# A change to a kernel

A Trainium2 kernel in raw Bass. Each change is traced through the code before it is run; then its result is given, and at the end why.

## The inputs

From the reference program:

~~~python
D_MODEL = 1024
BATCH = 1
SEQ = 512
DEPTH = 1
DEC_BATCH = 8
DEC_SEQ = 4
PAST_LEN = 1024
PAGE_SIZE = 128
NSA_HEADS = 16
NSA_GROUPS = 4
NSA_HPG = NSA_HEADS // NSA_GROUPS
NSA_DK = D_MODEL // NSA_HEADS
CMP_BLOCK = 32
CMP_STRIDE = 16
CMP_HID = 4 * NSA_DK
SEL_BLOCK = 64
N_SEL = 16
WINDOW = 512
FORCE_BONUS = 1e4
N_KV_SLOTS = 4
DIFF_HEADS = 8
DIFF_DD = D_MODEL // (2 * DIFF_HEADS)
DIFF_DV = 2 * DIFF_DD
D_FF = 4 * D_MODEL
NUM_BUCKETS = 32
MAX_DISTANCE = 128
Q_BLOCK = 128
EPS = 1e-6
NEG_INF = -1e30
TINY = 1e-30
SPLIT_SIZES = (NSA_HEADS * NSA_DK, 6 * NSA_GROUPS * NSA_DK, 3 * NSA_HEADS,
               2 * DIFF_HEADS * DIFF_DD, 2 * DIFF_HEADS * DIFF_DD, DIFF_HEADS * DIFF_DV,
               D_MODEL, D_MODEL)
SPLIT_POINTS = tuple(int(v) for v in np.cumsum(SPLIT_SIZES)[:-1])
N_IN = int(sum(SPLIT_SIZES))
kernel_name = "nsa_diffattn_gated_hybrid_step"
~~~

The reference program's inputs, by name, type and shape:

~~~text
x_prompt: float32 [1, 512, 1024]
x_sample: float32 [8, 4, 1024]
cache_nsa_kv: float32 [1, 80, 128, 4, 4, 64]
cache_diff_kv: float32 [1, 80, 128, 2, 8, 128]
cache_nsa_win: float32 [1, 8, 512, 2, 4, 64]
page_table: int32 [8, 8]
rel_bias_table: float32 [32, 24]
attn_norm: float32 [1, 1024]
w_in: float32 [1, 1024, 7728]
nsa_q_gain: float32 [1, 64]
nsa_k_gain: float32 [1, 64]
cmp_pe_k: float32 [1, 32, 64]
cmp_w1_k: float32 [1, 2048, 256]
cmp_w2_k: float32 [1, 256, 64]
cmp_pe_v: float32 [1, 32, 64]
cmp_w1_v: float32 [1, 2048, 256]
cmp_w2_v: float32 [1, 256, 64]
diff_q_gain: float32 [1, 64]
diff_k_gain: float32 [1, 64]
lambda_q1: float32 [1, 64]
lambda_k1: float32 [1, 64]
lambda_q2: float32 [1, 64]
lambda_k2: float32 [1, 64]
diff_subln: float32 [1, 128]
w_o: float32 [1, 1024, 1024]
mlp_norm: float32 [1, 1024]
w_up: float32 [1, 1024, 4096]
w_down: float32 [1, 4096, 1024]
~~~

## The kernel

This version passes the check below. Parts that the changes do not touch are left out, as marked.

~~~python
import math
from contextlib import ExitStack
import numpy as np
import concourse.bass as bass
from concourse import mybir
from concourse.alu_op_type import AluOpType as ALU
F32 = mybir.dt.float32
F32R = mybir.dt.float32r
I32 = mybir.dt.int32
ACT = mybir.ActivationFunctionType
AX = mybir.AxisListType
P = 128
D_MODEL = 1024
SEQ = 512
DEC_B, DEC_T = 8, 4
N_DEC = DEC_B * DEC_T
TOKENS = SEQ + N_DEC
# ... lines 18 to 20 left out
HEADS, GROUPS, DK = 16, 4, 64
HPG = HEADS // GROUPS
KVW = GROUPS * DK
CMP_BLOCK, CMP_STRIDE, CMP_HID = 32, 16, 256
# ... lines 25 to 27 left out
DHEADS, DD, DV = 8, 64, 128
D_FF = 4 * D_MODEL
BUCKETS, MAX_DIST = 32, 128
EPS = 1e-6
# ... lines 32 to 35 left out
KT = D_MODEL // P
QT = SEQ // P
TT = QT + 1
CW = 512
# ... lines 40 to 44 left out
    def __init__(self, eng, sem, base=0):
        self.eng, self.sem, self.base, self.n = eng, sem, base, 0
# ... lines 47 to 50 left out
class Space:
# ... lines 52 to 54 left out
    def sb(self, name, shape, dt=F32):
        return self.ctx.enter_context(self.nc.sbuf_tensor(f"{self.stage}_{name}", shape, dt))
    def ps(self, name, shape):
        return self.ctx.enter_context(self.nc.psum_tensor(f"{self.stage}_{name}", shape, F32))
    def sem(self, name):
        self.sems.append(self.nc.alloc_semaphore(f"{self.stage}_{name}"))
        return self.sems[-1]
# ... lines 62 to 68 left out
CHUNKS = (
# ... lines 70 to 77 left out
NC = len(CHUNKS)
# ... lines 79 to 81 left out
def bias_strips(d, first, n):
    t = d["kc_s"]
    return bass.AP(tensor=t.tensor, offset=t.offset + first * BROW + BTOP - 384, ap=[[BROW, n], [-1, P], [1, STRIP]])
def project(nc, d):
    with ExitStack() as ctx:
        s = Space(nc, ctx, "pj")
# ... lines 88 to 99 stand in the diff
        wg = s.sb("wg", [P, KT, 48])
        wgh = s.sb("wgh", [P, KT, 48], F32R)
        wgl = s.sb("wgl", [P, KT, 48], F32R)
        heads_gain = s.sb("heads_gain", [P, 4, DK])
        sq = s.sb("sq", [P, 2, CW])
        stat = s.sb("stat", [P, 2, 3, 8])
        y = s.sb("y", [P, 3, CW])
        tab = s.sb("tab", [BUCKETS + 1, 24])
        hot = s.sb("hot", [BUCKETS + 1, BROW])
        brow = s.sb("brow", [24, BROW])
        ps = s.ps("ps", [P, TT, CW])
        pt = s.ps("pt", [P, 2, CW])
# ... lines 112 to 124 stand in the diff
        squared, summed, rooted = s.sem("squared"), s.sem("summed"), s.sem("rooted")
        y_ready = s.sem("y_ready")
        stored = [s.sem(f"stored{k}") for k in range(3)]
# ... lines 128 to 133 stand in the diff
            k = (c * TT + (t + 1) % TT) % 3
            if c == NC:
                n = rows(t)
                return [(d["g"][t * P:t * P + n, :], y[0:n, k, 0:48])]
            if t < QT:
                out = d[name if name in ("q", "qd", "ga", "gb") else name + "_p"]
# ... lines 140 to 143 left out
            out = d[name][SEQ:TOKENS, :] if name in ("q", "qd", "ga", "gb") else d[name + "_s"]
            return [(out[:, at + P * j:at + P * (j + 1)], y[32 * j:32 * j + 32, k, 0:P]) for j in range(4)]
        stores = [0] * 3
        store_level = []
        for n, (c, t) in enumerate(units):
            stores[n % 3] += 16 * len(dests(c, t))
# ... lines 150 to 166 stand in the diff
            sp.wait_ge(bias_row, 4)
            sp.dma_start(bias_rows(d), brow[:]).then_inc(rows_out, 16)
            sp.dma_start(d["decb"], bass.AP(tensor=brow, offset=DEC_T - 1, ap=[[BROW, 24], [-1, DEC_T], [1, DECW]])
                         ).then_inc(bias_out, 16)
            n_normed = 0
# ... lines 172 to 177 stand in the diff
                    n_normed += 1
                    sp.wait_ge(y_ready, n_normed)
                else:
                    sp.wait_ge(bank_free[t], c + 2)
                for dst, src in dests(c, t):
                    sp.dma_start(dst, src).then_inc(stored[n % 3], 16)
# ... lines 184 to 213 stand in the diff
            split(1)
            act.wait_ge(rows_out, 16)
            for first, n in ((0, HEADS), (HEADS, DHEADS)):
# ... lines 217 to 222 stand in the diff
                cols = 48 if c == NC else (CW if t < QT else P)
                rws = rows(t) if c == NC else P
                if kind in ("query", "key", "key_value"):
                    a, b = (rws, cols) if kind != "key_value" else ((P, KVW) if t < QT else (64, P))
                    act.wait_ge(tile_done, n + 1)
                    if n_sq >= 2:
                        act.wait_ge(summed, 2 * (n_sq - 1))
                    nc.scalar.activation(sq[0:a, n_sq % 2, 0:b], ps[0:a, t, 0:b], ACT.Square).then_inc(squared, 1)
                    act.wait_ge(summed, 2 * n_sq + 2)
                    nc.scalar.activation(stat[0:a, n_sq % 2, 1, 0:b // DK], stat[0:a, n_sq % 2, 0, 0:b // DK],
                                         ACT.Sqrt).then_inc(rooted, 1)
                    n_sq += 1
                if kind == "gate":
                    act.wait_ge(tile_done, n + 1)
# ... lines 237 to 243 stand in the diff
        def _(dve):
            step = Chain(dve, dve_step)
            for t in range(TT):
                nc.vector.nop().then_inc(bank_free[t], 1)
# ... lines 248 to 274 stand in the diff
                                              ALU.mult)
            ins.then_inc(x_ready, 1)
# ... lines 277 to 282 stand in the diff
                                        ALU.subtract).then_inc(w_split, 1)
            split(1)
            dve.wait_ge(w_hi, 2)
            nc.vector.tensor_tensor(wgl[:], wg[:], wgh[:].bitcast(F32), ALU.subtract).then_inc(gates_split, 1)
            dve.wait_ge(heads_in, 64)
            for j in range(2):
                step(nc.vector.tensor_scalar(heads_gain[:, j, :], heads_gain[:, j, :], SCALE, None, ALU.mult))
            n_sq = 0
            for n, (c, t) in enumerate(units):
                kind = CHUNKS[c][1] if c < NC else "gate"
                cols = CW if t < QT else P
# ... lines 294 to 298 left out
                if kind in ("query", "key", "key_value"):
                    a, b = (P, cols) if kind != "key_value" else ((P, KVW) if t < QT else (64, P))
                    g = b // DK
                    m = n_sq % 2
                    dve.wait_ge(squared, n_sq + 1)
# ... lines 304 to 314 stand in the diff
                    row = {"q": 0, "qd": 1, "diff": 2, "nsa": 3, "win": 3}[CHUNKS[c][2]]
                    yv = y[0:a, k, 0:b].rearrange("p (g e) -> p g e", e=DK)
                    nc.vector.tensor_tensor(yv, ps[0:a, t, 0:b].rearrange("p (g e) -> p g e", e=DK),
# ... lines 318 to 356 stand in the diff
                        n = P if width == CW else width
# ... lines 358 to 363 stand in the diff
                        xk = slice(P * t, P * (t + 1))
                        pe.matmul(ps[:, t, 0:width], xh[:, k, xk], hi(k), start=k == 0, stop=False)
# ... lines 366 to 380 stand in the diff
    exact = BUCKETS // 2
    if dist < exact:
        return dist
    return min(exact + int(math.log(dist / exact) / math.log(MAX_DIST / exact) * (BUCKETS - exact)), BUCKETS - 1)
def bucket_hot():
# ... lines 386 to 392 left out
JP = CMP_STRIDE // 2
CHUNKS_PER_PAGE = PAGE // CMP_STRIDE
XW = GROUPS * P + 2
def compress(nc, d):
    with ExitStack() as ctx:
        s = Space(nc, ctx, "cm")
        raw = s.sb("raw", [P, 2, CMP_STRIDE, 2 * KVW])
        laid = s.sb("laid", [P, 2, GROUPS, CMP_STRIDE * DK])
        xh = s.sb("xh", [P, JP, XW], F32R)
        xl = s.sb("xl", [P, JP, XW], F32R)
# ... lines 403 to 409 left out
        ident = s.sb("ident", [P, P])
        gain = s.sb("gain", [P, DK])
        table = s.sb("table", [1, DEC_B * N_PAGES], I32)
        sq = s.sb("sq", [P, KVW])
        stat = s.sb("stat", [P, 3, GROUPS])
        out = s.sb("out", [P, 2, KVW])
        pt = s.ps("pt", [P, 4, CW])
        ph = s.ps("ph", [P, 2, CW])
        pc = s.ps("pc", [P, 2, CW])
# ... lines 419 to 423 left out
        turned, x_hi, x_lo = s.sem("turned"), s.sem("x_hi"), s.sem("x_lo")
        hid_mm, hid_ready, row_mm = s.sem("hid_mm"), s.sem("hid_ready"), s.sem("row_mm")
        squared, summed, rooted, step_sem, out_ready = (
            s.sem(n) for n in ("squared", "summed", "rooted", "dve_step", "out_ready"))
        stored = [s.sem(f"stored{k}") for k in range(2)]
        block = ctx.enter_context(nc.Block())
# ... lines 430 to 435 left out
        @block.sync
        def _(sp):
            sp.dma_start(table[:], d["page_table"]).then_inc(table_in, 16)
            sp.dma_start(ident[:], d["ident"]).then_inc(consts_in, 16)
            sp.dma_start(gain[:], spread(d["nsa_k_gain"], P)).then_inc(consts_in, 16)
            for k, x in enumerate("kv"):
                sp.dma_start(w2[:, k, :, :], d[f"cmp_w2_{x}"].rearrange("(h p) n -> p h n", p=P)).then_inc(consts_in, 16)
                with nc.allow_non_contiguous_dma("the position embedding, by contraction row"):
# ... lines 444 to 451 left out
            def load(pair, u):
                if pair >= 2:
                    sp.wait_ge(laid_out, 2 * (pair - 1))
                for b in range(2):
                    for pg in range(N_PAGES):
# ... lines 457 to 459 left out
                        sp.dma_start(raw[at:at + CHUNKS_PER_PAGE, u, :, :],
# ... lines 461 to 463 left out
            for pair in range(DEC_B // 2):
# ... lines 465 to 468 left out
                elif pair + 2 == DEC_B // 2:
                    sp.wait_ge(laid_out, 2 * (pair + 1))
                    sp.dma_start(raw[0:CHP, 0, :, :], nsa_p_chunks[:, :, 0:2 * KVW]).then_inc(raw_in[0], 16)
# ... lines 472 to 480 left out
        @block.scalar
        def _(act):
            for k in range(2):
                act.wait_ge(w1_in[k], 16)
                nc.scalar.activation(w1h[:, k, :, :], raw_w1[k], ACT.Copy).then_inc(w1_hi, 1)
            act.wait_ge(pe_ready, 1)
            act.wait_ge(pads, 2)
            def high_parts(n, r, jh):
                for g in range(GROUPS):
                    m = GROUPS * jh + g
                    act.wait_ge(turned, T_UNIT * n + m + 1)
                    if m == 0:
                        act.wait_ge(hid_mm, 2 * n + 1)
                    nc.scalar.activation(xh[:, 4 * jh:4 * jh + 4, r * g:r * (g + 1)],
                                         pt[:, m % 4, 0:4 * r].rearrange("p (j c) -> p j c", j=4), ACT.Copy).then_inc(x_hi, 1)
            def gelu(n, k, r):
                for ht in range(2):
                    act.wait_ge(hid_mm, 2 * n + ht + 2)
                    nc.scalar.activation(hid[:, k, ht, 0:4 * r], ph[:, ht, 0:4 * r], ACT.Gelu_apprx_tanh,
                                         bias=pe_h[:, 2 * k + ht:2 * k + ht + 1]).then_inc(hid_ready, 1)
            def norm(n, kn, r):
                act.wait_ge(row_mm, n + 1)
                nc.scalar.activation(sq[0:r, :], pc[0:r, 0, 0:KVW], ACT.Square).then_inc(squared, 1)
                act.wait_ge(summed, 2 * kn + 2)
                nc.scalar.activation(stat[0:r, 1, :], stat[0:r, 0, :], ACT.Sqrt).then_inc(rooted, 1)
            def run(units, key_no):
                for n, u, k, r in units:
                    high_parts(n, r, 0)
                    if k == 1:
                        norm(n - 1, key_no(u), r)
                    high_parts(n, r, 1)
                    gelu(n, k, r)
            with act.Fori(0, 2) as i:
                run(loop_units(i), lambda u: 2 * i + u)
            run(PROMPT, lambda u: DEC_B // 2)
        @block.vector
        def _(dve):
# ... lines 518 to 521 left out
            nc.vector.memset(xh[:, :, GROUPS * P:XW].bitcast(F32), 0.0).then_inc(pads, 1)
            nc.vector.memset(xl[:, :, GROUPS * P:XW].bitcast(F32), 0.0).then_inc(pads, 1)
            for k in range(2):
                dve.wait_ge(w1_hi, k + 1)
                nc.vector.tensor_tensor(w1l[:, k, :, :], raw_w1[k], w1h[:, k, :, :].bitcast(F32),
                                        ALU.subtract).then_inc(w1_lo, 1)
# ... lines 528 to 532 left out
            def lay_out(n, u, k, r, level):
                if k == 0:
                    dve.wait_ge(raw_in[u], level)
                nc.vector.tensor_copy(laid[0:r, k, :, :].rearrange("p g (j e) -> p g j e", e=DK),
                                      raw[0:r, u, :, KVW * k:KVW * (k + 1)].rearrange("p j (g e) -> p g j e", e=DK)
                                      ).then_inc(laid_out, 1)
            def low_parts(n, r, jh):
                for g in range(GROUPS):
                    m = GROUPS * jh + g
                    dve.wait_ge(x_hi, T_UNIT * n + m + 1)
                    view = (slice(None), slice(4 * jh, 4 * jh + 4), slice(r * g, r * (g + 1)))
                    nc.vector.tensor_tensor(xl[view], pt[:, m % 4, 0:4 * r].rearrange("p (j c) -> p j c", j=4),
                                            xh[view].bitcast(F32), ALU.subtract).then_inc(x_lo, 1)
            def rows(n, k, kn, r, step):
                dve.wait_ge(row_mm, n + 1)
                dve.wait_ge(stored[k], 16 * kn + 16)
                if k == 1:
                    nc.vector.tensor_copy(out[0:r, 1, :], pc[0:r, 1, 0:KVW]).then_inc(out_ready, 1)
                    return
                dve.wait_ge(squared, kn + 1)
                nc.vector.tensor_reduce(stat[0:r, 0, :], sq[0:r, :].rearrange("p (g e) -> p g e", e=DK),
                                        AX.X, ALU.add).then_inc(summed, 1)
                dve.wait_ge(summed, 2 * kn + 1)
                nc.vector.tensor_scalar(stat[0:r, 0, :], stat[0:r, 0, :], 1.0 / DK, EPS, ALU.mult, ALU.add).then_inc(summed, 1)
                dve.wait_ge(rooted, kn + 1)
                step(nc.vector.reciprocal(stat[0:r, 2, :], stat[0:r, 1, :]))
                view = out[0:r, 0, :].rearrange("p (g e) -> p g e", e=DK)
                step(nc.vector.tensor_tensor(view, pc[0:r, 0, 0:KVW].rearrange("p (g e) -> p g e", e=DK),
                                             stat[0:r, 2, :].unsqueeze(2).to_broadcast([r, GROUPS, DK]), ALU.mult))
                nc.vector.tensor_tensor(view, view, gain[0:r, :].unsqueeze(1).to_broadcast([r, GROUPS, DK]),
                                        ALU.mult).then_inc(out_ready, 1)
            def run(units, key_no, step, level):
                for j, (n, u, k, r) in enumerate(units):
                    lay_out(n, u, k, r, level)
                    low_parts(n, r, 0)
                    if j:
                        rows(n - 1, 1 - k, kn, r, step)
                    kn = key_no(u)
                    low_parts(n, r, 1)
                rows(n, k, kn, r, step)
# ... lines 573 to 576 left out
        @block.tensor
        def _(pe):
# ... lines 579 to 587 left out
            for x in range(4):
                ins = pe.matmul(ph[:, 0, x:x + 1], pe_row[0:1, P * x:P * (x + 1)], ident[0:1, 0:1], start=True, stop=True)
# ... lines 590 to 592 left out
            def turn(n, u, k, r, jh):
                for g in range(GROUPS):
# ... lines 595 to 597 left out
                    for j in range(4):
                        jp = 4 * jh + j
                        ins = pe.transpose(pt[:, m % 4, r * j:r * (j + 1)],
                                           laid[0:r, k, g, P * jp:P * (jp + 1)],
                                           ident[0:r, 0:r])
                    ins.then_inc(turned, 1)
            def hidden(n, k, r):
                for ht in range(2):
                    col = slice(P * ht, P * (ht + 1))
                    for jp in range(JP):
                        if ht == 0 and jp % 4 == 0:
                            pe.wait_ge(x_lo, T_UNIT * n + GROUPS * (jp // 4 + 1) + 1)
                        for half in range(2):
                            mh, ml = xh[:, jp, half:half + 4 * r], xl[:, jp, half:half + 4 * r]
# ... lines 612 to 643 left out
def lambda_steps(nc, dve, act_exp_done, lam, lv, step, ready):
# ... lines 645 to 647 left out
    nc.vector.tensor_reduce(lam[:, 1:3], lv[:, 0:2, :], AX.X, ALU.add).then_inc(ready, 1)
# ... lines 649 to 651 left out
def prompt_attention(nc, d):
    with ExitStack() as ctx:
# ... lines 654 to 671 left out
        sc = s.sb("sc", [P, 4, 2, SEQ])
# ... lines 673 to 681 left out
        ssum = s.sb("ssum", [P, QT * DHEADS])
        ident = s.sb("ident", [P, P])
        lam = s.sb("lam", [P, 4])
        lv = s.sb("lv", [P, 4, DD])
        gain = s.sb("gain", [P, DV])
# ... lines 687 to 696 left out
        combined, step_sem, lam_dot, lam_exp = s.sem("combined"), s.sem("dve_step"), s.sem("lam_dot"), s.sem("lam_exp")
# ... lines 698 to 700 left out
        block = ctx.enter_context(nc.Block())
# ... lines 702 to 737 left out
        def _(sp):
            sp.dma_start(ident[:], d["ident"]).then_inc(consts_in, 16)
            for j, name in enumerate(("lambda_q1", "lambda_k1", "lambda_q2", "lambda_k2")):
                sp.dma_start(lv[:, j, :], spread(d[name], P)).then_inc(consts_in, 16)
            sp.dma_start(gain[:], spread(d["diff_subln"], P)).then_inc(consts_in, 16)
            def tok(ap):
                return ap.rearrange("(t p) c -> p t c", p=P)
            def load_group(g, u):
                q_cols, cols = bass.ds(g * HPG * DK, HPG * DK), lambda slot: bass.ds(g * DK + slot * KVW, DK)
# ... lines 747 to 754 left out
                for dst, src in pairs:
                    sp.dma_start(dst, src).then_inc(g_in[u], 16)
            def load_head(h, u):
                cols = lambda slot: bass.ds(h * P + slot * 1024, P)
                for dst, src in ((dq[:, u, :, :], tok(d["qd"][0:SEQ, cols(0)])), (dk[:, u, :, :], tok(d["diff_p"][:, cols(0)])),
                                 (dv[:, u, :, :], tok(d["diff_p"][:, cols(1)])),
                                 (dstrip[:, u, :], d["toep"][bass.ds(h + HEADS, 1), :, 0:SEQ].rearrange("h p x -> (h p) x"))):
                    sp.dma_start(dst, src).then_inc(h_in[u], 16)
# ... lines 763 to 781 left out
        def _(pool):
            pool.wait_ge(combined, 2 * DM + 2)
            pool.dma_start(d["win_s"][:, 0:WINDOW - DEC_T, :], d["cache_win"][:, DEC_T:WINDOW, :]).then_inc(window_kept, 16)
            pool.wait_ge(combined, M_BASE + 2)
            step = Chain(pool, pool_step)
            for t in range(QT):
                step(nc.gpsimd.tensor_tensor(osq[:], ob[:, t, :, :], ob[:, t, :, :], ALU.mult))
                w = DV
                while w > 1:
                    w //= 2
                    step(nc.gpsimd.tensor_tensor(osq[:, :, 0:w], osq[:, :, 0:w], osq[:, :, w:2 * w], ALU.add))
                step(nc.gpsimd.tensor_scalar(ssum[:, DHEADS * t:DHEADS * (t + 1)], osq[:, :, 0], 1.0 / DV, EPS, ALU.mult, ALU.add))
                step(nc.gpsimd.tensor_tensor(ob[:, t, :, :], ob[:, t, :, :], gain[:].unsqueeze(1).to_broadcast([P, DHEADS, DV]),
                                             ALU.mult))
            nc.gpsimd.nop().then_inc(o_sq, 1)
            pool.wait_ge(window_kept, 16)
        @block.tensor
        def _(pe):
            pe.wait_ge(consts_in, 96)
            def turn_head(u, h, level, n):
                pe.wait_ge(h_in[u], level)
# ... lines 803 to 809 left out
            def turn_group(u, g, level, n, n_turned):
                pe.wait_ge(g_in[u], level)
# ... lines 812 to 822 left out
                pe.transpose(ps_t[:, 0, 0:CHP], kc[:, u, :, :].rearrange("p a e -> p (a e)"),
                             ident[0:CHP, 0:CHP]).then_inc(keys_mm, 1)
# ... lines 825 to 872 left out
        def _(act):
# ... lines 874 to 881 left out
            def copy(x, j, n):
# ... lines 883 to 885 left out
                nc.scalar.activation(p_t[0:r, j % 2, 0, 0:w], ps_t[0:r, 0, 0:w], ACT.Copy).then_inc(p_copied[0], 1)
# ... lines 887 to 893 left out
            with act.Fori(0, DHEADS // HEADS_AT_ONCE) as i:
                def next_head(j):
                    if j % DU == 0 and j // DU < HEADS_AT_ONCE:
                        act.wait_ge(keys_mm, 2 * HEADS_AT_ONCE * i + 2 * (j // DU) + 1)
                        nc.scalar.activation(q_t[:, 0, :], ps_s[:, 0, :], ACT.Copy).then_inc(q_copied, 1)
                run(HEAD_PASS, DU * HEADS_AT_ONCE * i, next_head)
            with act.Fori(0, GROUPS // 2) as i:
                def next_group(j):
                    if j in (0, NU):
                        for hp in range(2):
                            act.wait_ge(keys_mm, 10 * i + 2 * DHEADS + 5 * (j // NU) + 2 * hp + 1)
                            nc.scalar.activation(q_t[:, hp, :], ps_s[:, 2 * hp, :], ACT.Copy).then_inc(q_copied, 1)
                run(GROUP_PASS, N_BASE + 2 * NU * i, next_group)
            act.wait_ge(o_sq, 1)
            nc.scalar.activation(ssum[:], ssum[:], ACT.Sqrt).then_inc(o_root, 1)
        @block.vector
        def _(dve):
# ... lines 911 to 917 left out
            step = Chain(dve, step_sem)
# ... lines 919 to 924 left out
            def score(x, j, n):
# ... lines 926 to 928 left out
                for a in range(2):
                    nc.vector.tensor_tensor_reduce(out=sc[:, j % 4, a, 0:x.width], in0=ps_s[:, 2 * (j % 2) + a, 0:x.width],
                                                   in1=x.bias[a], scale=-1.0, scalar=x.clamp, op0=ALU.add, op1=ALU.min,
                                                   accum_out=nmax[:, j % 4, a:a + 1]).then_inc(scored, 1)
# ... lines 933 to 947 left out
            def combine_group(x, n, chain):
# ... lines 949 to 953 left out
                nc.vector.tensor_reduce(oa[:, u, t, P * hp:P * (hp + 1)].rearrange("p (h e) -> p h e", h=2),
                                        part[:, x.m % 2, :].rearrange("p (h b e) -> p h e b", h=2, e=DK),
                                        AX.X, ALU.add).then_inc(combined, 1)
# ... lines 957 to 1000 left out
            step = Chain(dve, step_sem, done)
# ... lines 1002 to 1026 left out
        half, dh = (r // 32) % 2, (r % 32) // DEC_T
# ... lines 1028 to 1036 left out
def decode_attention(nc, d):
    with ExitStack() as ctx:
# ... lines 1039 to 1077 left out
        ident = s.sb("ident", [P, P])
        lam = s.sb("lam", [P, 4])
        lv = part[:, 0:4 * DD].rearrange("p (v e) -> p v e", e=DD)
        gain = s.sb("gain", [P, DV])
# ... lines 1082 to 1103 left out
        step_sem, lam_dot, lam_exp = s.sem("dve_step"), s.sem("lam_dot"), s.sem("lam_exp")
        block = ctx.enter_context(nc.Block())
# ... lines 1106 to 1142 left out
        def _(sp):
# ... lines 1144 to 1208 left out
        def _(pool):
            with pool.Fori(0, PAIRS) as i:
                pool.wait_ge(nsa_out, i + 2)
                pool.sem_inc(begun_pool, 1)
                for b in range(2):
                    pool.dma_start(d["oa"][bass.ds(2 * DEC_T * i + SEQ + DEC_T * b, DEC_T), :].rearrange("t (h e) -> h t e", e=DK),
                                   o_n[ROWS * b:ROWS * (b + 1), :]).then_inc(nsa_stored, 16)
                pool.wait_ge(diff_out, i + 2)
                pool.sem_inc(begun_pool, 1)
                for b in range(2):
                    for half in range(2):
                        at = ROWS * b + 32 * half + 16 * half
                        pool.dma_start(d["ob"][bass.ds(2 * DEC_T * i + SEQ + DEC_T * b, DEC_T), 512 * half:512 * (half + 1)]
                                       .rearrange("t (h e) -> h t e", e=DV), o_d[at:at + 16, :]).then_inc(diff_stored, 16)
                pool.wait_ge(nsa_stored, 32 * i + 32)
                pool.sem_inc(o_n_free, 1)
                pool.wait_ge(diff_stored, 64 * i + 64)
                pool.sem_inc(o_d_free, 1)
            pool.wait_ge(nsa_stored, 32 * PAIRS)
            pool.wait_ge(diff_stored, 64 * PAIRS)
        @block.tensor
        def _(pe):
# ... lines 1231 to 1233 left out
            def turn(i, j):
                kind, k, m = STEPS[j]
                bank = ps_t[:, j % 3, :]
                if kind in ("sel", "win"):
                    src, arrived = (sel, sel_in) if kind == "sel" else (win, win_in)
# ... lines 1239 to 1243 left out
                elif kind in ("sel_n", "win_n", "dif_n"):
                    src = {"sel_n": sel_n, "win_n": win_n, "dif_n": dk_n}[kind]
# ... lines 1246 to 1263 left out
                elif kind == "p_sel" or kind == "p_win":
# ... lines 1265 to 1267 left out
                    for x in range(4):
                        cols = slice(P * (4 * k + x), P * (4 * k + x + 1))
# ... lines 1270 to 1343 left out
            with pe.Fori(0, PAIRS) as i:
# ... lines 1345 to 1347 left out
                for x in range(16):
                    src = qp if x < 8 else qd
# ... lines 1350 to 1367 left out
        def _(act):
            act.wait_ge(lam_dot, 1)
            nc.scalar.activation(lam[:, 1:3], lam[:, 1:3], ACT.Exp).then_inc(lam_exp, 1)
            with act.Fori(0, PAIRS) as i:
                def exp(kind, tile, level):
                    act.wait_ge(max_ready, 4 * i + level)
                    nc.scalar.activation(tile, tile, ACT.Exp, scale=-1.0, bias=nm[:, kind, 3:4],
                                         accum_out=rs[:, kind:kind + 1]).then_inc(probs, 1)
                for j in range(0, N, 2):
                    act.wait_ge(turned, N * i + j + 1 + TURN_CREDIT)
                    todo = pieces(j)
                    for x, (rows, cols) in enumerate(todo):
                        ins = nc.scalar.activation(slot[rows, j % 3, cols], ps_t[rows, j % 3, cols], ACT.Copy)
                    ins.then_inc(copied[0], 1)
                    if j == LAST[FEW] + 2:
                        exp(0, s_cmp[:], 1)
                        exp(2, s_win[:], 2)
                    if j == LAST[FEW] + 12:
                        exp(1, s_sel[:], 3)
                    if j == LAST[DIF1] + 2:
                        exp(3, s_dif[:], 4)
                act.wait_ge(o_sq, 2 * i + 2)
                nc.scalar.activation(rr[:, 7:8], rr[:, 6:7], ACT.Sqrt).then_inc(o_root, 1)
        @block.vector
        def _(dve):
# ... lines 1393 to 1398 left out
            step = Chain(dve, step_sem)
# ... lines 1400 to 1408 left out
            with dve.Fori(0, PAIRS) as i:
                chain = Chain(dve, step_sem, CHAIN * i + done)
                def lowest(kind, piece, out, in0, in1, last=None):
                    stand()
                    ins = nc.vector.tensor_tensor_reduce(out=out, in0=in0, in1=in1, scale=-1.0, scalar=3e38 if kind else 1e29,
                                                         op0=ALU.add, op1=ALU.min,
                                                         accum_out=nm[:, kind, piece:piece + 1])
# ... lines 1416 to 1421 left out
                def read(group):
                    dve.wait_ge(scores_mm, 6 * i + group + 1)
                    bank = ps_s[:, group % 2, :]
                    if group in (SEL0, SEL1):
                        cols = slice(CW * group, CW * (group + 1))
# ... lines 1427 to 1439 left out
                    else:
                        k = group - DIF0
                        cols = slice(CW * k, CW * (k + 1))
# ... lines 1443 to 1532 left out
FT = HALF // P
WS = 2048
PAIR = TOKENS // 2
def finish(nc, d):
    with ExitStack() as ctx:
# ... lines 1538 to 1545 left out
        wh = s.sb("wh", [P, 2, WS], F32R)
        wl = s.sb("wl", [P, 2, WS], F32R)
# ... lines 1548 to 1552 left out
        ident = s.sb("ident", [P, P])
        gain = s.sb("gain", [P, D_MODEL])
        ssum = s.sb("ssum", [P, TT])
        rstd = s.sb("rstd", [P, TT])
        ps = s.ps("ps", [P, 8, CW])
        h_in, consts_in = s.sem("h_in"), s.sem("consts_in")
        o_in = [s.sem(f"o_in{k}") for k in range(4)]
        w_in = [s.sem(f"w_in{k}") for k in range(2)]
        w_hi, w_split = s.sem("w_hi"), s.sem("w_split")
# ... lines 1562 to 1566 left out
        y_turned, y_ready, y_out = s.sem("y_turned"), s.sem("y_ready"), s.sem("y_out")
        step_sem, zeroed, y_zeroed, second_part = (s.sem(n) for n in ("dve_step", "zeroed", "y_zeroed", "second_part"))
        block = ctx.enter_context(nc.Block())
        rows = lambda t: P if t < QT else N_DEC
# ... lines 1571 to 1585 left out
        def _(sp):
            def load(n):
                if n >= 2:
                    sp.wait_ge(w_split, n - 1)
                src, k = piece(n)
                sp.dma_start(w[:, n % 2, :].rearrange("p (k c) -> p k c", k=k), src).then_inc(w_in[n % 2], 16)
            for u, (t, k) in enumerate(units):
                if u >= 4:
                    sp.wait_ge(turned, u - 3)
                cols = slice(CW * k, CW * (k + 1))
                for j, name in enumerate(("ga", "oa", "gb", "ob")):
                    sp.dma_start(places[u % 4][0:rows(t), j, :], d[name][P * t:P * t + rows(t), cols]).then_inc(o_in[u % 4], 16)
                if u == 0:
                    sp.dma_start(ident[:], d["ident"]).then_inc(consts_in, 16)
                    sp.dma_start(gain[:], spread(d["mlp_norm"], P)).then_inc(consts_in, 16)
                if u == 3:
                    load(0)
                    load(1)
            for t in range(TT):
                src = d["x_prompt"][P * t:P * (t + 1), :] if t < QT else d["x_sample"]
                sp.dma_start(h[0:rows(t), t, :], src).then_inc(h_in, 16)
            for n in range(2, N_ALL):
                load(n)
            for t in range(TT):
                sp.wait_ge(y_ready, t + 1)
                dst = d["y_prompt"][P * t:P * (t + 1), :] if t < QT else d["y_sample"]
                sp.dma_start(dst, h[0:rows(t), t, :]).then_inc(y_out, 16)
            sp.wait_ge(y_out, 16 * TT)
        @block.gpsimd
        def _(pool):
            for u, (t, k) in enumerate(units):
                b = places[u % 4][0:rows(t)]
                pool.wait_ge(o_in[u % 4], 64 * (u // 4 + 1))
                nc.gpsimd.tensor_tensor(b[:, 2, :], b[:, 2, :], b[:, 3, :], ALU.mult).then_inc(second_part, 1)
            pool.wait_ge(turned, len(units))
            nc.gpsimd.memset(yt[:], 0.0).then_inc(y_zeroed, 1)
            pool.wait_ge(w_hi, 5)
            nc.gpsimd.tensor_tensor(wl[:, 0, :], w[:, 0, :], wh[:, 0, :].bitcast(F32), ALU.subtract).then_inc(w_split, 1)
        @block.scalar
        def _(act):
# ... lines 1626 to 1634 left out
            def high_parts(u):
                t, k = units[u % len(units)]
                act.wait_ge(turned, u + 1)
                nc.scalar.activation(th[:, 4 * k:4 * k + 4, P * t:P * t + rows(t)],
                                     ps[:, 6 + u % 2, 0:4 * rows(t)].rearrange("p (k c) -> p k c", k=4),
                                     ACT.Copy).then_inc(t_hi, 1)
# ... lines 1641 to 1679 left out
        def _(dve):
            step = Chain(dve, step_sem)
# ... lines 1682 to 1775 left out
        def _(pe):
            pe.wait_ge(consts_in, 32)
            def turn(u):
# ... lines 1779 to 1783 left out
                src = places[u % 4] if u < len(units) else places[u % 2]
# ... lines 1785 to 1791 left out
            for n in range(NO):
                pe.wait_ge(w_split, n + 1)
                hi = wh[:, n % 2, :].rearrange("p (k c) -> p k c", k=KT)
                lo = wl[:, n % 2, :].rearrange("p (k c) -> p k c", k=KT)
# ... lines 1796 to 1817 left out
            for half in range(2):
                first = NO + 2 * NU * half
                with pe.Fori(0, NU // 2) as i:
                    for u in range(2):
                        at = NU * half + 2 * i + u
                        pe.wait_ge(w_split, first + 2 * i + u + 1)
                        hi = wh[:, u, :].rearrange("p (k c) -> p k c", k=KT)
                        lo = wl[:, u, :].rearrange("p (k c) -> p k c", k=KT)
# ... lines 1826 to 1830 left out
                with pe.Fori(0, NU // 2) as i:
                    for u in range(2):
# ... lines 1833 to 1835 left out
                        hi = wh[:, u, :].rearrange("p (k c) -> p k c", k=FT)
# ... lines 1837 to 1893 left out
    for name, shape, _ in OUTPUTS:
# ... lines 1895 to 1898 left out
~~~

## The check

Each version is built for the chip and then run in the instruction-level simulator with its race detector on. The run must end, and the outputs must be finite and agree with the reference within bounds. A version can fail by a data race, a semaphore race, a deadlock, NaN or inf, wrong values, a read of memory that it has not written, or a refusal by the build. The simulator fills memory that was never written with NaN and refuses most reads of bytes that still belong to an earlier tile.

## Change 1, to the kernel above

~~~diff
--- before.py
+++ after.py
@@ -88,12 +88,13 @@
         x = s.sb("x", [P, TT, D_MODEL])
         xh = s.sb("xh", [P, KT, SEQ], F32R)
         xl = s.sb("xl", [P, KT, SEQ], F32R)
-        xf = s.sb("xf", [P, 2, CW])
+        squares = s.sb("squares", [P, D_MODEL])
         xsam = s.sb("xsam", [P, KT, N_DEC])
         ident = s.sb("ident", [P, P])
         gain = s.sb("gain", [P, KT])
         ssum = s.sb("ssum", [P, TT])
         rstd = s.sb("rstd", [P, TT])
+        rsq = s.sb("rsq", [P, TT])
         w = s.sb("w", [P, 2, KT, CW])
         wh = s.sb("wh", [P, 2, KT, CW], F32R)
         wl = s.sb("wl", [P, 2, KT, CW], F32R)
@@ -112,13 +113,14 @@
         ssum_set = s.sem("ssum_set")
         gains_in, table_in, heads_in = s.sem("gains_in"), s.sem("table_in"), s.sem("heads_in")
         x_in = [s.sem(f"x_in{t}") for t in range(TT)]
-        x_sq, x_rstd, x_scaled = s.sem("x_sq"), s.sem("x_rstd"), s.sem("x_scaled")
-        x_turned, x_copied, x_hi, x_ready = s.sem("x_turned"), s.sem("x_copied"), s.sem("x_hi"), s.sem("x_ready")
+        x_sq, x_rstd = s.sem("x_sq"), s.sem("x_rstd")
+        x_turned, x_hi, x_ready = s.sem("x_turned"), s.sem("x_hi"), s.sem("x_ready")
         mask_row, bias_mm, bias_row, bias_out = s.sem("mask_row"), s.sem("bias_mm"), s.sem("bias_row"), s.sem("bias_out")
         rows_out = s.sem("rows_out")
         w_in = [s.sem(f"w_in{u}") for u in range(2)]
         wg_in = s.sem("wg_in")
         w_hi, w_split = s.sem("w_hi"), s.sem("w_split")
+        first_in = [s.sem(f"first_in{h}") for h in range(2)]
         first_hi, first_split, gates_split = s.sem("first_hi"), s.sem("first_split"), s.sem("gates_split")
         tile_done = s.sem("tile_done")
         bank_free = [s.sem(f"bank_free{t}") for t in range(TT)]
@@ -128,6 +130,7 @@
         dve_step, act_step = s.sem("dve_step"), s.sem("act_step")
         block = ctx.enter_context(nc.Block())
         rows = lambda t: P if t < QT else N_DEC
+        KH = KT // 2
         units = [(c, t) for c in range(NC + 1) for t in (QT, *range(QT))]
         def dests(c, t):
             name, at = (CHUNKS[c][2], CHUNKS[c][3]) if c < NC else ("g", 0)
@@ -150,17 +153,20 @@
             store_level.append(stores[n % 3])
         @block.sync
         def _(sp):
-            for t in range(TT):
-                src = d["x_prompt"][t * P:(t + 1) * P, :] if t < QT else d["x_sample"]
-                sp.dma_start(x[0:rows(t), t, :], src).then_inc(x_in[t], 16)
+            for t in range(QT):
+                sp.dma_start(x[:, t, :], d["x_prompt"][t * P:(t + 1) * P, :]).then_inc(x_in[t], 16)
             sp.dma_start(ident[:], d["ident"]).then_inc(gains_in, 16)
             with nc.allow_non_contiguous_dma("a column of gains"):
                 sp.dma_start(gain[:], d["attn_norm"].rearrange("(k p) -> p k", p=P)).then_inc(gains_in, 16)
+            w_view = d["w_in"].rearrange("(k p) n -> p k n", p=P)
+            for half in range(2):
+                k = slice(KH * half, KH * (half + 1))
+                sp.dma_start(w[:, 0, k, :], w_view[:, k, CHUNKS[0][0]:CHUNKS[0][0] + CW]).then_inc(first_in[half], 16)
+            for j in range(4):
+                sp.dma_start(x[32 * j:32 * j + 32, QT, :], d["x_sample"]).then_inc(x_in[QT], 16)
             sp.dma_start(tab[0:BUCKETS, :], d["rel_bias_table"]).then_inc(table_in, 16)
             sp.dma_start(hot[:], d["bucket_hot"]).then_inc(table_in, 16)
-            w_view = d["w_in"].rearrange("(k p) n -> p k n", p=P)
-            for c in range(2):
-                sp.dma_start(w[:, c, :, :], w_view[:, :, CHUNKS[c][0]:CHUNKS[c][0] + CW]).then_inc(w_in[c], 16)
+            sp.dma_start(w[:, 1, :, :], w_view[:, :, CHUNKS[1][0]:CHUNKS[1][0] + CW]).then_inc(w_in[1], 16)
             for j, name in enumerate(("nsa_q_gain", "diff_q_gain", "diff_k_gain", "nsa_k_gain")):
                 sp.dma_start(heads_gain[:, j, :], spread(d[name], P)).then_inc(heads_in, 16)
             sp.dma_start(wg[:], w_view[:, :, G_N:G_N + 48]).then_inc(wg_in, 16)
@@ -172,6 +178,8 @@
             for n, (c, t) in enumerate(units):
                 if t == QT and c + 2 < NC:
                     sp.wait_ge(tile_done, TT * c + 1)
+                    if c == 0:
+                        sp.wait_ge(first_split, 2)
                     at = CHUNKS[c + 2][0]
                     sp.dma_start(w[:, c % 2, :, :], w_view[:, :, at:at + CW]).then_inc(w_in[c % 2], 16)
                 if c < NC and CHUNKS[c][1] in ("query", "key", "key_value"):
@@ -184,30 +192,32 @@
             sp.wait_ge(bias_out, 16 * 3)
             for k in range(3):
                 sp.wait_ge(stored[k], stores[k])
-        def x_tile(sc, t):
-            return x[0:rows(t), t, :]
         @block.scalar
         def _(act):
-            act.wait_ge(ssum_set, 1)
-            for t in range(TT):
-                act.wait_ge(x_in[t], 16)
+            def square(t):
+                act.wait_ge(x_in[t], 16 if t < QT else 64)
                 if t:
                     act.wait_ge(x_sq, t)
-                nc.scalar.activation(xf[0:rows(t), :, :].rearrange("p a b -> p (a b)"), x[0:rows(t), t, :], ACT.Square,
-                                     accum_out=ssum[0:rows(t), t:t + 1]).then_inc(x_sq, 1)
+                nc.scalar.activation(squares[:], x[:, t, :], ACT.Square, accum_out=ssum[:, t:t + 1]).then_inc(x_sq, 1)
+            def high_parts(k):
+                act.wait_ge(x_turned, k + 1)
+                nc.scalar.activation(xh[:, k, :], pt[:, k % 2, :], ACT.Copy, scale=gain[:, k:k + 1]).then_inc(x_hi, 1)
+            act.wait_ge(ssum_set, 1)
+            square(0)
+            square(1)
+            act.wait_ge(gains_in, 16 * 2)
+            for k in range(KT):
+                high_parts(k)
+            for t in range(2, TT):
+                square(t)
+            for half in range(2):
+                k = slice(KH * half, KH * (half + 1))
+                act.wait_ge(first_in[half], 16)
+                nc.scalar.activation(wh[:, 0, k, :], w[:, 0, k, :], ACT.Copy).then_inc(first_hi, 1)
             act.wait_ge(x_rstd, 1)
             nc.scalar.activation(rstd[:], ssum[:], ACT.Sqrt).then_inc(x_sq, 1)
-            act.wait_ge(x_rstd, 2)
-            for t in range(2, TT):
-                nc.scalar.activation(x[0:rows(t), t, :], x[0:rows(t), t, :], ACT.Copy,
-                                     scale=rstd[0:rows(t), t:t + 1]).then_inc(x_scaled, 1)
-            act.wait_ge(w_in[0], 16)
-            nc.scalar.activation(wh[:, 0, :, :], w[:, 0, :, :], ACT.Copy).then_inc(first_hi, 1)
-            for k in range(KT):
-                act.wait_ge(x_copied, k + 1)
-                nc.scalar.activation(xh[:, k, :], xf[:, k % 2, :], ACT.Copy).then_inc(x_hi, 1)
             def split(c):
-                act.wait_ge(w_in[c % 2], 16 * (c // 2 + 1))
+                act.wait_ge(w_in[c % 2], 16 * (c // 2 + (1 if c % 2 else 0)))
                 if c >= 2:
                     act.wait_ge(tile_done, TT * (c - 1))
                 nc.scalar.activation(wh[:, c % 2, :, :], w[:, c % 2, :, :], ACT.Copy).then_inc(w_hi, 1)
@@ -217,6 +227,7 @@
                 act.dma_start(d["toep"][first:first + n, :, :], bias_strips(d, first, n)).then_inc(bias_out, 16)
             act.wait_ge(wg_in, 16)
             nc.scalar.activation(wgh[:], wg[:], ACT.Copy).then_inc(w_hi, 1)
+            act.wait_ge(x_rstd, 2)
             n_sq = 0
             for n, (c, t) in enumerate(units):
                 kind = CHUNKS[c][1] if c < NC else "gate"
@@ -237,7 +248,7 @@
                     if n >= 3:
                         act.wait_ge(stored[n % 3], store_level[n - 3])
                     nc.scalar.activation(y[0:rws, n % 3, 0:cols], ps[0:rws, t, 0:cols],
-                                         ACT.Sigmoid).then_inc(bank_free[t], 1)
+                                         ACT.Sigmoid, scale=rstd[0:rws, t:t + 1]).then_inc(bank_free[t], 1)
                 if t == QT - 1 and c + 2 < NC:
                     split(c + 2)
         @block.vector
@@ -248,27 +259,11 @@
             nc.vector.nop().then_inc(w_split, 1)
             nc.vector.memset(ssum[:], 1.0).then_inc(ssum_set, 1)
             nc.vector.memset(tab[BUCKETS:BUCKETS + 1, :], NEG).then_inc(mask_row, 1)
-            dve.wait_ge(x_sq, TT)
-            nc.vector.tensor_scalar(ssum[:], ssum[:], 1.0 / D_MODEL, EPS, ALU.mult, ALU.add).then_inc(x_rstd, 1)
-            dve.wait_ge(x_sq, TT + 1)
-            nc.vector.reciprocal(rstd[:], rstd[:]).then_inc(x_rstd, 1)
-            dve.wait_ge(x_rstd, 2)
-            for t in range(2):
-                nc.vector.tensor_scalar(x[:, t, :], x[:, t, :], rstd[:, t:t + 1], None, ALU.mult).then_inc(x_scaled, 1)
             dve.wait_ge(gains_in, 16 * 2)
-            def gained(k):
-                dve.wait_ge(x_turned, k + 1)
-                if k >= 2:
-                    dve.wait_ge(x_ready, k - 1)
-                nc.vector.tensor_scalar(xf[:, k % 2, :], pt[:, k % 2, :], gain[:, k:k + 1], None,
-                                        ALU.mult).then_inc(x_copied, 1)
-            gained(0)
             for k in range(KT):
-                if k + 1 < KT:
-                    gained(k + 1)
                 dve.wait_ge(x_hi, k + 1)
-                nc.vector.tensor_tensor(xl[:, k, :], xf[:, k % 2, :], xh[:, k, :].bitcast(F32),
-                                        ALU.subtract).then_inc(x_ready, 1)
+                nc.vector.scalar_tensor_tensor(out=xl[:, k, :], in0=pt[:, k % 2, :], scalar=gain[:, k:k + 1],
+                                               in1=xh[:, k, :].bitcast(F32), op0=ALU.mult, op1=ALU.subtract).then_inc(x_ready, 1)
             dve.wait_ge(x_turned, KT + 1)
             for k in range(KT):
                 ins = nc.vector.tensor_scalar(xsam[:, k, :], pt[:, 0, N_DEC * k:N_DEC * (k + 1)], gain[:, k:k + 1], None,
@@ -277,6 +272,18 @@
             for j in range(4):
                 dve.wait_ge(bias_mm, j + 1)
                 nc.vector.tensor_copy(brow[:, 389 * j:389 * (j + 1)], ps[0:24, j, 0:389]).then_inc(bias_row, 1)
+            dve.wait_ge(x_sq, TT)
+            nc.vector.tensor_scalar(ssum[:], ssum[:], 1.0 / D_MODEL, EPS, ALU.mult, ALU.add).then_inc(x_rstd, 1)
+            for half in range(2):
+                k = slice(KH * half, KH * (half + 1))
+                dve.wait_ge(first_hi, half + 1)
+                nc.vector.tensor_tensor(wl[:, 0, k, :], w[:, 0, k, :], wh[:, 0, k, :].bitcast(F32),
+                                        ALU.subtract).then_inc(first_split, 1)
+            dve.wait_ge(x_sq, TT + 1)
+            nc.vector.reciprocal(rstd[:], rstd[:]).then_inc(x_rstd, 1)
+            dve.wait_ge(x_rstd, 2)
+            step(nc.vector.tensor_tensor(rsq[:], rstd[:], rstd[:], ALU.mult))
+            step(nc.vector.tensor_scalar(rsq[:], rsq[:], 1.0 / DK, None, ALU.mult))
             def split(c):
                 dve.wait_ge(w_hi, c + 1 if c >= 2 else 1)
                 nc.vector.tensor_tensor(wl[:, c % 2, :, :], w[:, c % 2, :, :], wh[:, c % 2, :, :].bitcast(F32),
@@ -304,11 +311,12 @@
                     nc.vector.tensor_reduce(stat[0:a, m, 0, 0:g], sq[0:a, m, 0:b].rearrange("p (g e) -> p g e", e=DK),
                                             AX.X, ALU.add).then_inc(summed, 1)
                     dve.wait_ge(summed, 2 * n_sq + 1)
-                    nc.vector.tensor_scalar(stat[0:a, m, 0, 0:g], stat[0:a, m, 0, 0:g], 1.0 / DK, EPS,
+                    nc.vector.tensor_scalar(stat[0:a, m, 0, 0:g], stat[0:a, m, 0, 0:g], rsq[0:a, t:t + 1], EPS,
                                             ALU.mult, ALU.add).then_inc(summed, 1)
                     if kind == "key_value":
                         raw = (slice(0, P), slice(KVW, CW)) if t < QT else (slice(64, P), slice(0, P))
-                        nc.vector.tensor_copy(y[raw[0], k, raw[1]], ps[raw[0], t, raw[1]]).then_inc(dve_step, 1)
+                        nc.vector.tensor_scalar(y[raw[0], k, raw[1]], ps[raw[0], t, raw[1]], rstd[raw[0], t:t + 1], None,
+                                                ALU.mult).then_inc(dve_step, 1)
                         step.n += 1
                     dve.wait_ge(rooted, n_sq + 1)
                     step(nc.vector.reciprocal(stat[0:a, m, 2, 0:g], stat[0:a, m, 1, 0:g]))
@@ -318,39 +326,38 @@
                                                    stat[0:a, m, 2, 0:g].unsqueeze(2).to_broadcast([a, g, DK]),
                                             ALU.mult).then_inc(bank_free[t], 1)
                     dve.wait_ge(bank_free[t], c + 2)
-                    nc.vector.tensor_tensor(yv, yv, heads_gain[0:a, row:row + 1, :].to_broadcast([a, g, DK]),
-                                            ALU.mult).then_inc(y_ready, 1)
+                    nc.vector.scalar_tensor_tensor(out=yv, in0=yv, scalar=rstd[0:a, t:t + 1],
+                                                   in1=heads_gain[0:a, row:row + 1, :].to_broadcast([a, g, DK]),
+                                                   op0=ALU.mult, op1=ALU.mult).then_inc(y_ready, 1)
                     n_sq += 1
                 elif kind == "plain":
-                    nc.vector.tensor_copy(y[:, k, 0:cols], ps[:, t, 0:cols]).then_inc(bank_free[t], 1)
+                    nc.vector.tensor_scalar(y[:, k, 0:cols], ps[:, t, 0:cols], rstd[:, t:t + 1], None,
+                                            ALU.mult).then_inc(bank_free[t], 1)
                 if t == QT - 1 and c + 2 < NC:
                     split(c + 2)
-        @block.gpsimd
-        def _(pool):
-            pool.wait_ge(first_hi, 1)
-            nc.gpsimd.tensor_tensor(wl[:, 0, :, :], w[:, 0, :, :], wh[:, 0, :, :].bitcast(F32), ALU.subtract).then_inc(first_split, 1)
         @block.tensor
         def _(pe):
+            pe.wait_ge(gains_in, 16 * 2)
+            for t in range(QT):
+                pe.wait_ge(x_in[t], 16)
+            for k in range(KT):
+                if k >= 2:
+                    pe.wait_ge(x_ready, k - 1)
+                for t in range(QT):
+                    ins = pe.transpose(pt[:, k % 2, P * t:P * (t + 1)], x[:, t, P * k:P * (k + 1)], ident[:])
+                ins.then_inc(x_turned, 1)
+            pe.wait_ge(x_in[QT], 64)
+            pe.wait_ge(x_ready, KT - 1)
+            for k in range(KT):
+                ins = pe.transpose(pt[:, 0, N_DEC * k:N_DEC * (k + 1)], x[0:N_DEC, QT, P * k:P * (k + 1)],
+                                   ident[0:N_DEC, 0:N_DEC])
+            ins.then_inc(x_turned, 1)
             pe.wait_ge(table_in, 32)
             pe.wait_ge(mask_row, 1)
             for j in range(4):
                 pe.matmul(ps[0:24, j, 0:389], tab[:], hot[:, 389 * j:389 * (j + 1)], start=True, stop=True).then_inc(bias_mm, 1)
-            pe.wait_ge(gains_in, 16 * 2)
-            pe.wait_ge(x_scaled, TT)
-            for k in range(KT):
-                if k >= 2:
-                    pe.wait_ge(x_copied, k - 1)
-                for t in range(QT):
-                    ins = pe.transpose(pt[:, k % 2, P * t:P * (t + 1)], x[:, t, P * k:P * (k + 1)], ident[:])
-                ins.then_inc(x_turned, 1)
-            pe.wait_ge(x_copied, KT)
-            for k in range(KT):
-                ins = pe.transpose(pt[:, 0, N_DEC * k:N_DEC * (k + 1)], x[0:N_DEC, QT, P * k:P * (k + 1)],
-                                   ident[0:N_DEC, 0:N_DEC])
-            ins.then_inc(x_turned, 1)
-            pe.wait_ge(bias_row, 4)
             pe.wait_ge(x_ready, KT + 1)
-            def chunk(u, c, width, hi, lo, raw):
+            def chunk(u, c, width, hi, lo, raw, split_waits=()):
                 pe.wait_ge(bank_free[QT], c + 1)
                 for k in range(KT):
                     for j in range(4 if width == CW else 1):
@@ -358,6 +365,8 @@
                         ins = pe.matmul(ps[32 * j:32 * j + 32, QT, 0:n], xsam[:, k, :], raw(k)[:, n * j:n * (j + 1)],
                                         start=k == 0, stop=k == KT - 1)
                 ins.then_inc(tile_done, 1)
+                for sem, level in split_waits:
+                    pe.wait_ge(sem, level)
                 for t in range(QT):
                     pe.wait_ge(bank_free[t], c + 1)
                     for k in range(KT):
@@ -366,15 +375,16 @@
                         pe.matmul(ps[:, t, 0:width], xh[:, k, xk], lo(k), start=False, stop=False)
                         ins = pe.matmul(ps[:, t, 0:width], xl[:, k, xk], hi(k), start=False, stop=k == KT - 1)
                     ins.then_inc(tile_done, 1)
-            def full(u, c):
-                chunk(u, c, CW, lambda k: wh[:, u, k, :], lambda k: wl[:, u, k, :], lambda k: w[:, u, k, :])
-            pe.wait_ge(first_split, 1)
+            def full(u, c, split_waits=()):
+                chunk(u, c, CW, lambda k: wh[:, u, k, :], lambda k: wl[:, u, k, :], lambda k: w[:, u, k, :], split_waits)
+            for half in range(2):
+                pe.wait_ge(first_in[half], 16)
+            full(0, 0, ((first_split, 2), (bias_row, 4)))
             with pe.Fori(0, NC // 2) as i:
-                for u in range(2):
-                    pe.wait_ge(w_split, 2 * i + u + 1)
-                    full(u, 2 * i + u)
-            pe.wait_ge(w_split, NC)
-            full(0, NC - 1)
+                for u in (1, 0):
+                    c = 2 * i + 2 - u
+                    pe.wait_ge(w_split, c + 1)
+                    full(u, c)
             pe.wait_ge(gates_split, 1)
             chunk(0, NC, 48, lambda k: wgh[:, k, :], lambda k: wgl[:, k, :], lambda k: wg[:, k, :])
 def bucket_of(dist):
~~~

### Trace

**Step 1. The hunks in order.**
- Buffers: `xf` becomes `squares` [P,1024], and `rsq` [P,TT] is new.
- Semaphores: `x_scaled` and `x_copied` go. `first_in[0..1]` arrives.
- SP: `x_sample` is loaded four times into x[32j:32j+32, QT]. Chunk 0 of `w` comes in two halves on `first_in`, and the reload at c == 0 gains a wait on `first_split` 2.
- ACT: squares, then `xh` straight from `pt` with scale `gain`, half splits, Sqrt, a new level in `split`, a wait on `x_rstd` 2, and Sigmoid scaled by `rstd`.
- DVE: `xl` by `scalar_tensor_tensor`, and the rstd work moved later. It also makes `wl` for chunk 0, `rsq`, and outputs scaled by rstd.
- Pool: the block is removed.
- PE: transposes come first, then the bias matmuls. Chunk 0 is peeled, and the loop takes u in (1, 0).

**Step 2. Space.** `squares` is 1024 × 4 = 4096 bytes, as `xf` was (2 × 512 × 4). `rsq` adds 20 bytes per partition before padding. PSUM keeps 5 + 2 = 7 banks. Growth is negligible.

**Step 3. Sample rows.** Are all 128 partitions of x[:, QT] written before `square(4)` reads `x[:, t, :]`? N_DEC = 32, so j = 0..3 covers 0–127. Each DMA adds 16, and ACT and PE both wait for 64, the complete total. No partial count can satisfy either wait.

**Step 4. Handoff of `pt`, first trips.**
- k=0: PE writes bank 0 and x_turned becomes 1. ACT reads it and x_hi becomes 1; DVE then reads bank 0 and `xh`, and x_ready becomes 1.
- k=1: bank 1, the same sequence.
- k=2: PE waits `x_ready, k - 1` = 1, so DVE has finished with bank 0. ACT finished earlier, because DVE waited on `x_hi`.

Can ACT and DVE meet in one bank? ACT reads k+1 in the other bank. Reading k+2 needs x_turned k+3, which needs x_ready k+1. That orders DVE's read of k first.

**Step 5. `pt`, last trips.** k=7 waits for x_ready 6, so k=5 has left bank 1. The sample transposes go to bank 0 (8 × 32 = 256 columns) after `x_ready, KT - 1` = 7, so k=6 is finished. DVE may still read bank 1 for k=7, which is another bank. DVE then waits x_turned 9, writes `xsam`, and x_ready reaches 9, which is PE's `KT + 1`.

**Step 6. Operands.** The `scalar_tensor_tensor` has in0 in PSUM and in1 and the scalar in SBUF: one PSUM tensor input, within the limit the Trainium skill's PSUM page gives. `gain` is ordered by `gains_in` 32 on both ACT and DVE. ACT writes fl(pt·gain) rounded to F32R, and DVE subtracts that value from pt·gain. The residual is right to fp32 rounding. On the sample tile the raw kv form uses y, ps and rstd all at partition 64, so the starts agree. In the in-place gain product, both tensor inputs start at partition 0. The stat scaling mixes a pointer scalar (`rsq`) with an immediate EPS; the skill asks that two pointers share a dtype, and here only one scalar is a pointer. ACT Copy with a pointer scale was already in the removed code.

**Step 7. Squares and rstd.** `square(t)` waits `x_sq, t`, so consecutive writes of `squares` are ordered; `square(2)` waits for 2 after the high parts. `ssum_set` orders the memset. DVE waits x_sq 5, scales `ssum`, and x_rstd becomes 1. ACT Sqrt makes x_sq 6. DVE reciprocal makes x_rstd 2. Could the `x_rstd` 1 wait block chunk 0? ACT issues both `first_hi` copies before it, and DVE reaches the `ssum` line after four bias copies that need only PE. No cycle appears.

**Step 8. Who reads rstd and rsq.** ACT's Sigmoid comes after `act.wait_ge(x_rstd, 2)`. DVE itself waits x_rstd 2 after the reciprocal. The two `rsq` operations go through `step`. Chain's body is left out, but other dependent pairs rely on it to order consecutive operations.

**Step 9. Arithmetic.** With p the unnormalised product, the wanted value is r·p. The mean square is r²·Σp²/64, and `rsq` = r²/64, so EPS is added at the right scale. The final factor is p · reciprocal · rstd · gain, correct. Plain, raw kv and Sigmoid outputs each multiply by rstd once. For t = QT, ps partition 32j+i is sample row i, and the replicated x gives rstd for that same row. The gate unit uses partitions 0–31. Kinds in the omitted CHUNKS lines cannot be checked.

**Step 10. Bias banks.** The bias matmuls write ps banks 0–3, and DVE copies them out. PE drops its earlier `bias_row` wait. Does chunk 0 overwrite them? Its sample part writes bank 4 only; then `split_waits` demands first_split 2 and bias_row 4 before t = 0.

**Step 11. Chunk 0 weights.** The raw sample matmuls read w[:, 0] after both `first_in` are 16. DVE's `wl` halves wait for first_hi 1 and 2. The removed Pool block carried just the first_hi wait. SP's reload for chunk 2 could overtake the splitting, since tile_done 1 now arrives without a split. The new `sp.wait_ge(first_split, 2)` closes that, covering ACT through DVE's wait on first_hi.

**Step 12. w_in levels.** Slot 0 no longer counts chunk 0: chunk 2 waits 16, chunk 4 waits 32. Slot 1: chunk 1 waits 16·(0+1), chunk 3 waits 32. These match the loads. Each later reload for c waits tile_done 5c+1, and PE began c only after w_split c+1. `split(2)` waits tile_done 5 before touching wh[:, 0].

**Step 13. The PE loop.** The old form ran NC//2 pairs plus `full(0, NC - 1)`, so NC is odd. Now i=0 gives c=1 (u=1) and c=2 (u=0), and a middle i gives 2i+1 and 2i+2. The last i gives NC−2 and NC−1. w_split starts at 1 by the nop; split(1) makes 2, which c=1 needs. split(2) is issued by ACT and DVE at chunk 0's t=3, after tile_done 5, making 3. bank_free levels c+1 still match one increment per chunk.

**Step 14. Progress across engines.** SP's first blocking wait is bias_row 4, after all initial loads. ACT's wait for rows_out follows SP's DMA. DVE's split(1) needs w_hi 1, issued before that ACT wait. PE's chunk 0 needs first_split and bias_row, both made before DVE's loop. Nothing waits in a ring.

**Step 15. Weighing.** No fault was found in the printed lines. The riskiest new access is the overwrite of w[:, 0] for chunk 2 while chunk 0 may still be splitting, closed by `sp.wait_ge(first_split, 2)`. The remaining doubt is builder acceptance of the new operand forms and the omitted lines. The version is expected to pass.

Verdict before the run: it passes the check (chance of passing: 88 in 100).

### Result

The version passed the check. It also gave the right result on a Trainium2 chip.

## Why change 1 passed

A near version failed with a data race:

~~~text
RaceCondition: Single-core race (core 0)
WRITE(pj_w) without proper synchronization with prior op READ(pj_w) which is DVE instruction #24, but this WRITE is only synchronized with DVE instructions through #22. The current op is SDMA packets on HWDGE queue of SP (qSPDynamicHW) engines 0,1,2,3,4,5,6,7,8,9,10,11,12,13,14,15 (#22 on engine 0).
Prior Instruction I-717 : DVE TensorTensor wait:S[pj_first_hi]>=1 out=[dt.float32r@pj_wl_set:[[8192, 128], [1, 2048]]] in=[dt.float32@pj_w_set:[[8192, 128], [1, 2048]], dt.float32@pj_wh_set:[[8192, 128], [1, 2048]]] op=AluOpType.subtract  update:S[pj_first_split]++1
[cut]
~~~

From that version to this one:

~~~diff
--- before.py
+++ after.py
@@ -179,4 +179,6 @@
                 if t == QT and c + 2 < NC:
                     sp.wait_ge(tile_done, TT * c + 1)
+                    if c == 0:
+                        sp.wait_ge(first_split, 2)
                     at = CHUNKS[c + 2][0]
                     sp.dma_start(w[:, c % 2, :, :], w_view[:, :, at:at + CW]).then_inc(w_in[c % 2], 16)
@@ -356,5 +358,5 @@
                 pe.matmul(ps[0:24, j, 0:389], tab[:], hot[:, 389 * j:389 * (j + 1)], start=True, stop=True).then_inc(bias_mm, 1)
             pe.wait_ge(x_ready, KT + 1)
-            def chunk(u, c, width, hi, lo, raw):
+            def chunk(u, c, width, hi, lo, raw, split_waits=()):
                 pe.wait_ge(bank_free[QT], c + 1)
                 for k in range(KT):
@@ -364,7 +366,6 @@
                                         start=k == 0, stop=k == KT - 1)
                 ins.then_inc(tile_done, 1)
-                if width == CW and isinstance(c, int) and c == 0:
-                    pe.wait_ge(first_split, 2)
-                    pe.wait_ge(bias_row, 4)
+                for sem, level in split_waits:
+                    pe.wait_ge(sem, level)
                 for t in range(QT):
                     pe.wait_ge(bank_free[t], c + 1)
@@ -375,9 +376,9 @@
                         ins = pe.matmul(ps[:, t, 0:width], xl[:, k, xk], hi(k), start=False, stop=k == KT - 1)
                     ins.then_inc(tile_done, 1)
-            def full(u, c):
-                chunk(u, c, CW, lambda k: wh[:, u, k, :], lambda k: wl[:, u, k, :], lambda k: w[:, u, k, :])
+            def full(u, c, split_waits=()):
+                chunk(u, c, CW, lambda k: wh[:, u, k, :], lambda k: wl[:, u, k, :], lambda k: w[:, u, k, :], split_waits)
             for half in range(2):
                 pe.wait_ge(first_in[half], 16)
-            full(0, 0)
+            full(0, 0, ((first_split, 2), (bias_row, 4)))
             with pe.Fori(0, NC // 2) as i:
                 for u in (1, 0):
~~~

The place most likely to break is the refill of `w[:, 0]` for chunk 2. Chunk 0's raw sample matmuls now run before its split is awaited, so `tile_done` reaches 1 from `ins.then_inc(tile_done, 1)` while DVE may still be reading `w[:, 0, k, :]` for `wl`. SP's `sp.wait_ge(tile_done, TT * c + 1)` is a wait for 1 at c == 0 and says nothing about that subtraction. The added `sp.wait_ge(first_split, 2)` covers both DVE halves, and ACT's reads too, since each half waits on `first_hi`.

The near version lacked that line. Its message names a write of `pj_w` by the SP queue against DVE `I-717`, a TensorTensor waiting `pj_first_hi` >= 1 and reading 2048 elements per partition (4 × 512, the first half). SP was ordered with DVE only through #22, and the read is #24. PE's own `first_split` wait stood after the sample increment in both versions, so passing it as `split_waits` changes no order for SP.

Before the change, `pe.wait_ge(first_split, 1)` stood ahead of all of chunk 0's matmuls, so `tile_done` 1 implied that Pool's subtraction was finished. The deciding rule, that a writer must be ordered after every reader, comes from the message and the code. The near version on a chip: not run.

The trace in hindsight. The forecast was right. Step 11 decided it: `tile_done` 1 "now arrives without a split", and `sp.wait_ge(first_split, 2)` closes the refill, the same pair the near message reports. The recounts hold: waits of 16 and 32 in both slots of `w_in`, `x_turned` 9, `x_ready` 9, and 7 PSUM banks. Step 8 rested on the left-out body of `Chain`, and step 9 on the left-out `CHUNKS`. The pass settles both for this kernel, along with the builder's acceptance of the new operand forms.

To carry over. When a wait on a split is moved behind the first consumer's increment, check every reuse of the source buffer that is gated only by that increment. It needs a wait that covers the split's readers.
